# A change to a kernel

A Trainium2 kernel in raw Bass. Each change is traced through the code before it is run; then its result is given, and at the end why.

## The inputs

From the reference program:

~~~python
D_MODEL = 1024
BATCH = 1
SEQ = 256
DEPTH = 2
N_A = DEPTH // 2
N_B = DEPTH - N_A
HEAD_DIM = 64
CHUNK = 128
N_SG = 12
SG_WIDTH = N_SG * HEAD_DIM
DIL_PAIRS = ((128, 1), (512, 4), (2048, 16))
HEADS_PER_DIL = 4
N_DIL_HEADS = HEADS_PER_DIL * len(DIL_PAIRS)
DIL_Q_WIDTH = N_DIL_HEADS * HEAD_DIM
DIL_OUT_WIDTH = HEADS_PER_DIL * HEAD_DIM
N_MEM = 256
MEM_HEADS = 4
MEM_WIDTH = MEM_HEADS * HEAD_DIM
N_EXPERTS = 16
N_EXPERT_GROUPS = 4
EXPERTS_PER_GROUP = N_EXPERTS // N_EXPERT_GROUPS
TOP_K = 2
D_EXPERT = 1024
MOE_BLOCK = 128
ALPHA = (2 * DEPTH) ** 0.25
BETA = (8 * DEPTH) ** -0.25
LN_EPS = 1e-5
ATT_SCALE = 1.0 / math.sqrt(HEAD_DIM)
RET_HEADS = 8
RET_DK = 64
RET_DV = 128
RET_CHUNK = 128
RET_THETA = 10000.0
DSA_HEADS = 8
DSA_DIM = 64
ROT_DIM = DSA_DIM // 4
ROPE_THETA = 500000.0
IDX_HEADS = 4
IDX_DIM = 64
TOPK_MAX = 256
Q_BLOCK = 128
RWKV_HEADS = 8
RWKV_DIM = 64
DECAY_LORA = 64
AAA_LORA = 64
GATE_LORA = 128
RWKV_GN_EPS = 64e-5
D_FF = 2816
RMS_EPS = 1e-6
def setup_inputs(seed=0):
    out = dict(first_inputs(seed))
    for name, value in second_inputs(seed + 1).items():
        if name != "x":
            out[name + "_2"] = value
    return out
def setup_inputs(seed=0):
    import zlib
    import numpy as np
    out = dict(_drawn_inputs(seed))
    spreads = {}
    factors = {'sg_ln_g': 7.659,
     'sg_ln_b': 3.231,
     'norm_ffa_2': 2.7,
     'rwkv_w2_2': 8.0,
     'rwkv_a0_2': 2.848,
     'rwkv_k_k_2': 26.378,
     'rwkv_k_a_2': 5.21,
     'rwkv_ln_w_2': 16.819,
     'rwkv_ln_b_2': 23.986,
     'norm_ffb_2': 4.198,
     'norm_final_2': 22.842}
    for name, (base, spread) in spreads.items():
        noise = np.random.default_rng([zlib.crc32(name.encode()), seed]).standard_normal(out[name].shape)
        drawn = base * np.exp(spread * noise) if base else spread * noise
        out[name] = __import__('jax').numpy.asarray(drawn.astype(out[name].dtype))
    for name, factor in factors.items():
        out[name] = (out[name] * factor).astype(out[name].dtype)
    return out
~~~

## The kernel

This version passes the check below. Parts that the changes do not touch are left out, as marked.

~~~python
from contextlib import ExitStack
import math
import numpy as np
import concourse.bass as bass
from concourse import mybir
F32 = mybir.dt.float32
F32R = mybir.dt.float32r
I32 = mybir.dt.int32
ALU = mybir.AluOpType
ACT = mybir.ActivationFunctionType
AX = mybir.AxisListType
P = 128
D = 1024
KC = D // P
SEQ = 256
T = SEQ // P
LAYERS = 2
# ... lines 18 to 20 left out
DIL_HEADS, DIL_OUT = 12, 4
# ... lines 22 to 24 left out
EXPERTS, GROUPS = 16, 4
CAP = 64
# ... lines 27 to 37 left out
SCALE = 1.0 / math.sqrt(HD)
NEG = -1e30
PAD_LOW = -3e38
MARK = 3e38
# ... lines 42 to 46 left out
BANKS = 4
# ... lines 48 to 77 left out
def constants():
    f = np.float32
    i = np.arange(P)
    s, t = i[:, None], i[None, :]
    one = {}
    one["ident"] = np.eye(P, dtype=f)
# ... lines 84 to 90 stand in the diff
    one["reldist"] = (k - q).astype(f).reshape(P, -1)
    for d in DILATIONS:
        ok = (k <= q) & ((q - k) % d == 0) & ((q - k) // d <= DIL_WINDOW)
        one[f"dil{d}"] = np.where(ok, 0.0, NEG).astype(f).reshape(P, -1)
# ... lines 95 to 114 left out
    two["decay"] = dec.astype(f).reshape(P, -1)
    two["causal"] = np.where(k <= q, 0.0, NEG).astype(f).reshape(P, -1)
    for name, rot, theta in (("ret", HD, 10000.0), ("rot", ROT, 500000.0)):
        inv = (f(theta) ** (-np.arange(0, rot, 2, dtype=f) / f(rot))).astype(f)
        ang = (np.arange(SEQ, dtype=f)[:, None] * inv[None, :]).astype(f)
# ... lines 120 to 125 stand in the diff
        for name, v in part.items():
            at[name] = (n, n + v.shape[1])
            n += v.shape[1]
            cols.append(np.ascontiguousarray(v, f))
        out.append((at, np.ascontiguousarray(np.concatenate(cols, 1))))
    return out
class Counter:
    def __init__(self, semaphore, step=1, start=0):
        self.semaphore, self.step, self.n, self.base = semaphore, step, start, 0
    def value(self, n):
        v = n * self.step
        return v if isinstance(self.base, int) and self.base == 0 else self.base + v
    def next(self, k=1):
        self.n += k
        return self.value(self.n)
    def peek(self):
        return self.value(self.n + 1)
class Ring:
    def __init__(self, size):
        self.size, self.n, self.rounds = size, 0, 0
    def take(self):
        place, turn = self.n % self.size, self.n // self.size
        self.n += 1
        return place, turn
    def value(self, turn, step=1):
        v = turn * step
        return v if isinstance(self.rounds, int) and self.rounds == 0 else self.rounds * step + v
def build(nc, a, out, regions=("A", "moe0", "B", "moe1", "two"), layers_two=LAYERS):
    (c1_at, _), (c2_at, _) = constants()
    NC = max(max(v[1] for v in c1_at.values()), max(v[1] for v in c2_at.values()))
    with ExitStack() as ctx:
        def sb(name, shape, dt=F32):
            return ctx.enter_context(nc.sbuf_tensor(name, shape, dt))
        def sem(name):
            return ctx.enter_context(nc.semaphore(name))
# ... lines 161 to 166 left out
        X = sb("x_tok", [P, T, D])
        XT, XH = sb_twice("x_chan", [P, KC, SEQ])
        H, H_parts = sb_twice("h_tok", [P, T, D])
        GB = sb("norm_gain_bias", [P, 2, D])
        C = sb("tables", [P, NC + 512])
        ARENA = 21760
        W, W_parts = sb_twice("arena", [P, ARENA])
        ps = ctx.enter_context(nc.psum_tensor("psum", [P, 8, 512], F32))
# ... lines 175 to 192 left out
        def tab(at, name, *shape):
            lo, hi = at[name]
            v = C[:, lo:hi]
            if shape:
                v = v.rearrange("p (a b) -> p a b", b=shape[-1])
            return v
        ident = tab(c1_at, "ident")
        def stage_semaphores(tag, slots):
            return ([sem(f"piece_full{b}{tag}") for b in range(BANKS)],
# ... lines 202 to 208 stand in the diff
        s_full, s_free, s_slot, s_acc_full, s_acc_free, s_used, s_v2p, s_a2p, s_v2a, s_a2v = SEMS["A"]
        def use(semaphores):
            nonlocal s_full, s_free, s_slot, s_acc_full, s_acc_free, s_used, s_v2p, s_a2p, s_v2a, s_a2v
            s_full, s_free, s_slot, s_acc_full, s_acc_free, s_used, s_v2p, s_a2p, s_v2a, s_a2v = semaphores
        s_aj = sem("sum_job_used")
        s_result = sem("result_in_x")
        s_nb = sem("passes_known")
        s_hi, s_split = sem("high_parts"), sem("weights_split")
        s_gates = sem("gates_full")
        s_half = sem("expert_rows_used")
        s_x, s_root_known = sem("tokens_ready"), sem("token_roots")
        s_exp = sem("sparse_exponentials")
        s_factors = sem("dilated_factors_known")
        s_room = sem("arena_free_for_experts")
        s_routed = sem("channels_read_by_router")
# ... lines 224 to 230 stand in the diff
            def __init__(self, eng, name):
                self.e, self.name = eng, name
# ... lines 233 to 293 left out
            def high(self, in_h=False):
# ... lines 295 to 297 left out
                before = self.in_high.get(buf)
                self.in_high[buf] = self.jobs.n
                return buf, before
            def skip(self, k=1):
                self.pieces.n += k
            def take(self):
                return self.pieces.take()[0]
            def filled(self):
                return self.pieces.value((self.pieces.n - 1) // BANKS + 1)
            def emptied(self):
                return self.pieces.value((self.pieces.n - 1) // BANKS + 1)
            def read_out(self, n):
                return self.pieces.value(n // BANKS + 2)
# ... lines 311 to 318 left out
            def mm(self, *args, **kw):
                return nc.tensor.matmul(*args, **kw)
# ... lines 321 to 360 left out
        class Stream(Engine):
            before = None
# ... lines 363 to 376 left out
            def load(self, src, n, width):
                s, r = self.jobs.take()
                self.wait_slot(() if self.before is None else (s,))
                self.e.dma_start(ring[:, s, :n * width].rearrange("p (k n) -> p k n", n=width),
                                 src.rearrange("(k p) n -> p k n", p=P)).then_inc(s_slot[s], 16)
# ... lines 382 to 395 left out
        class Relay(Engine):
            def freed(self, jobs=1, pieces=1):
                for _ in range(pieces):
                    b, r = self.pieces.take()
                self.e.wait_ge(s_full[b], self.pieces.value(r + 1))
                self.jobs.n += jobs
                self.e.sem_inc(s_used, jobs)
            def pad(self):
# ... lines 404 to 406 left out
                if k:
                    b, r = (self.pieces.n - 1) % BANKS, (self.pieces.n - 1) // BANKS
                    self.e.wait_ge(s_full[b], self.pieces.value(r + 1))
                    self.jobs.n += k
                    self.e.sem_inc(s_used, k)
        class Lanes(Engine):
            def other_jobs(self, k):
                self.jobs.n += k
            def sync(self):
                self.e.drain()
            def pad(self, owner=False):
                while self.pieces.n % BANKS:
                    if owner:
                        b = self.take()
                        self.e.wait_ge(s_full[b], self.filled())
                        self.e.nop().then_inc(s_free[b], 1)
                    else:
# ... lines 424 to 436 stand in the diff
            elif len(shape) == 3:
                r = r.rearrange("p (a b c) -> p a b c", b=shape[1], c=shape[2])
            return r
# ... lines 440 to 446 left out
        CAT_L, X_L, MEM_H, MEM_L = (view(lo, KC, SEQ, of=W_parts) for lo in (3584, 5632, 0, 7680))
# ... lines 448 to 453 left out
        XG, PM, PG, PGT = lay(KC, P), lay(T, P), lay(T, P), lay(SEQ)
# ... lines 455 to 469 left out
        LSUM, MX, NMX, RCP = (tiny(DIL_HEADS, T) for _ in range(4))
        ST, MVAR, RSTD = tiny(T, 12, 6)[:, :, 0:4, :], tiny(T, 2), tiny(T)
        EPS, LNEPS, READY = tiny(1), tiny(1), tiny(1)
        SGB = tiny(N_SG)
        NORMS = (("ln1_g", 0), ("ln1_b", 0), ("ln1_g", 1), ("ln1_b", 1), ("ln2_g", 0), ("ln2_b", 0))
        NORM_COLS = tiny(len(NORMS) * KC)
        NORM_ROWS = sb("norm_rows", [len(NORMS) * KC, P])
# ... lines 477 to 485 stand in the diff
        LSE, LW = tiny(DIL_HEADS, T), tiny(DIL_HEADS, T)
        LM, LS4 = tiny(DIL_OUT, T), tiny(DIL_OUT, T)
        NPASS = sb("n_passes", [1, 1], I32)
        ones_t = tab(c1_at, "ones")
# ... lines 490 to 497 left out
        def flat(x):
            return x.rearrange("p a b -> p (a b)")
# ... lines 500 to 503 left out
        pe, v, s, g, sp = (Tensor(nc.tensor, "pe"), Lanes(nc.vector, "v"), Lanes(nc.scalar, "s"),
                           Relay(nc.gpsimd, "g"), Stream(nc.sync, "sp"))
# ... lines 506 to 508 left out
        def copy_channels(en, mine, dst, n_chunks, gain=None, bias=None):
            for i, c in enumerate(range(0, n_chunks, 2)):
# ... lines 511 to 516 left out
                for j in range(m):
                    src, o = ps[:, b, j * SEQ:(j + 1) * SEQ], dst[:, c + j, :]
                    if gain is not None:
# ... lines 520 to 522 left out
                        else:
                            last = nc.scalar.activation(o, src, ACT.Identity, scale=gain[:, c + j:c + j + 1],
                                                        bias=bias[:, c + j:c + j + 1])
                    elif mine:
                        last = nc.vector.tensor_copy(o, src)
# ... lines 528 to 537 stand in the diff
                        pe.e.wait_ge(s_free[b], pe.pieces.value((entry + i) // BANKS + 1))
                    for j in range(2):
                        c = 2 * i + j
                        last = nc.tensor.transpose(ps[:, b, j * SEQ + t * P:j * SEQ + (t + 1) * P],
                                                   src[:, t, c * P:(c + 1) * P], ident)
                    if t == T - 1:
                        last.then_inc(s_full[b], 1)
            return entry
        def chunk_ready(entry, k):
            if k % 2 == 0:
                pe.e.wait_ge(s_free[(entry + k // 2) % BANKS], pe.read_out(entry + k // 2))
        def pe_scores(heads, q, k, first_inc=None):
            for h in heads:
                b = pe.take()
                pe.e.wait_ge(s_free[b], pe.emptied())
# ... lines 553 to 558 left out
        def v_scores(heads, probs, bias=None, settle=True):
# ... lines 560 to 578 left out
            elif settle:
                for n in range(v.pieces.n - len(heads), v.pieces.n):
                    v.e.wait_ge(s_free[(n) % BANKS], v.read_out(n))
        def s_scores(heads, probs, bias=False):
            for h in heads:
                if bias:
# ... lines 585 to 587 left out
                    for t in range(T):
                        last = nc.scalar.activation(probs[:, h, t, :], BUF["scores"][:, i, t, :], ACT.Exp,
                                                    bias=NMX[:, h, t:t + 1], accum_out=LSUM[:, h, t:t + 1])
                    last.then_inc(s_a2v, 1)
                else:
# ... lines 593 to 595 left out
                    for t in range(T):
                        last = nc.scalar.activation(probs[:, h, t, :], ps[:, b, t * SEQ:(t + 1) * SEQ], ACT.Exp,
                                                    bias=NMX[:, h, t:t + 1], scale=SCALE,
# ... lines 599 to 607 left out
        def pe_values(heads, probs, val, out_head, first, final, bank0=4):
# ... lines 609 to 614 left out
            def values(h, i, n):
# ... lines 616 to 639 left out
        def v_norm(buf, n, eps, gain=None, bias=None):
# ... lines 641 to 678 left out
        def v_gain_and_bias(loads):
            v.e.wait_ge(s_load["gb"], 16 * loads)
            v.sync()
            for t in range(T):
                nc.vector.tensor_tensor(X[:, t, :], X[:, t, :], GB[:, 0, :], ALU.mult)
            v.sync()
            for t in range(T):
                nc.vector.tensor_tensor(X[:, t, :], X[:, t, :], GB[:, 1, :], ALU.add)
        def s_load_gb(gain, bias, n, wait=True):
# ... lines 688 to 738 left out
        def v_add_experts(l, between=None):
# ... lines 740 to 764 left out
        def pe_a():
# ... lines 766 to 768 left out
            mem, x = (MEM_H, MEM_L), (XH, X_L)
# ... lines 770 to 775 left out
            pe.e.wait_ge(s_free[done % BANKS], pe.read_out(done))
            for i in range(2 * SG // BLK):
# ... lines 778 to 782 left out
                if i == 1:
                    pe.e.wait_ge(s_load["sgw"], 32)
                    for i4 in range(2):
                        pe.transposes([(j * P, SGW[:, i4 * 4 + j, :], P, P) for j in range(4)])
                if i == 2:
                    pe.transposes([(j * P, SGW[:, 8 + j, :], P, P) for j in range(4)])
                    pe.e.wait_ge(s_load["norms"], 16 * len(NORMS))
# ... lines 790 to 793 left out
            pe.e.wait_ge(s_v2p, pe.c["v2p"].next())
            for i in range(3):
                b = pe.take()
                pe.e.wait_ge(s_free[b], pe.emptied())
# ... lines 798 to 802 left out
            pe.e.wait_ge(s_free[(q_piece) % BANKS], pe.read_out(q_piece))
# ... lines 804 to 806 left out
            pe.e.wait_ge(s_v2p, pe.c["v2p"].next())
            pe.to_channels(UG, 6)
            for n in range(3):
                pe.e.wait_ge(s_free[(pe.pieces.n - 1 - n) % BANKS], pe.read_out(pe.pieces.n - 1 - n))
            pe.e.wait_ge(s_acc_free, pe.c["accf"].peek())
# ... lines 812 to 814 left out
            for n in (pe.pieces.n - 2, pe.pieces.n - 1):
                pe.e.wait_ge(s_free[n % BANKS], pe.read_out(n))
# ... lines 817 to 825 stand in the diff
            copy_piece(s, MK[0])
            s_high(XH, None, 6)
# ... lines 828 to 844 left out
            s_part_high()
            s.skip(3)
# ... lines 847 to 852 stand in the diff
            s_root_table()
            s_part_high()
            s.skip(5)
        def v_a():
# ... lines 857 to 869 left out
            v.e.wait_ge(s_load["tables1"], 16)
# ... lines 871 to 889 left out
            v.e.wait_ge(s_load["gb"], 32)
# ... lines 891 to 910 left out
            nc.vector.nop().then_inc(s_v2p, 1)
# ... lines 912 to 916 left out
            nc.vector.tensor_tensor(CAT_L[:, 6:8, :], mem_out, f32(CAT_H[:, 6:8, :]), ALU.subtract).then_inc(s_acc_free, 1)
# ... lines 918 to 938 left out
        def sp_a():
            sp.blocks(a["w_mem_k"][0], 0, MEM_W)
            sp.e.wait_ge(s_load["mem"], 16)
            sp.blocks(a["w_mem_v"][0], 0, MEM_W)
            sp.blocks(a["w_in_a"], 0, (RAW - 2) * BLK)
            sp.e.dma_start(C[:, P:a["tables1"].shape[1]], a["tables1"][:, P:]).then_inc(s_load["tables1"], 16)
# ... lines 945 to 951 stand in the diff
            sp.blocks(a["w_in_a"], (RAW - 2) * BLK, 2 * SG + MEM_W)
# ... lines 953 to 958 left out
        def pe_score_pair(p, q, k):
            banks = []
            for _ in range(2):
                banks.append(pe.take())
                pe.e.wait_ge(s_free[banks[-1]], pe.emptied())
# ... lines 964 to 974 left out
        def pe_value_pair(p, turned, out, val, probs):
            for n in turned:
                pe.e.wait_ge(s_free[n % BANKS], pe.read_out(n))
# ... lines 978 to 981 left out
        def pe_b():
            pe.stage("B")
            entry = pe_turn_tokens(X)
# ... lines 985 to 990 left out
            pe.e.wait_ge(s_free[q_piece % BANKS], pe.read_out(q_piece))
# ... lines 992 to 1001 left out
            def values(p, turned):
# ... lines 1003 to 1055 left out
        def s_b():
# ... lines 1057 to 1060 left out
            gain, bias = norm_col("ln2_g", 0), norm_col("ln2_b", 0)
            for c in range(0, KC, 2):
                b = s.take()
                s.e.wait_ge(s_full[b], s.filled())
                for j in range(2):
                    last = nc.scalar.activation(XH[:, c + j, :], ps[:, b, j * SEQ:(j + 1) * SEQ], ACT.Identity,
                                                scale=gain[:, c + j:c + j + 1], bias=bias[:, c + j:c + j + 1])
# ... lines 1068 to 1125 left out
        def v_b():
# ... lines 1127 to 1241 left out
            nc.vector.tensor_tensor(flat(B_CAT_L[:, 2:4, :]), ps[:, 7, :], flat(f32(CAT_H[:, 2:4, :])),
                                    ALU.subtract).then_inc(s_acc_free, 1)
# ... lines 1244 to 1282 left out
            return {2: (None if l == 0 else 5, 4), 3: (2, 3)}.get(j, (None, None))
        def spare_loaded(l, i):
# ... lines 1285 to 1316 stand in the diff
                opened = [pe.take() for _ in range(2)]
                for b in opened:
                    pe.e.wait_ge(s_free[b], pe.emptied())
                return opened
            def step(j, opened, act, spares=(None, None)):
                rows = []
                for spare in spares:
# ... lines 1324 to 1327 left out
                    else:
                        pe.e.wait_ge(s_spare[spare], spare_loaded(l, spare))
# ... lines 1330 to 1341 left out
            def half_step(half, opened):
                rows = []
                for e in range(2):
                    slot = pe.job()
                    pe.e.wait_ge(s_slot[slot], pe.landed())
                    rows.append(COLUMN_ROWS[slot])
                for kk in range(2):
                    for e in range(2):
# ... lines 1350 to 1367 stand in the diff
                read(gathered[0])
                gate = two_pieces()
                step(0, gate, XG)
                return gate, gathered[1]
            def rest(begun, first=False):
                gate, second_half = begun
                up = two_pieces()
                step(0, up, XG)
                for j in range(1, 4):
                    if j == 2:
                        read(second_half)
                    step(j, gate, XG, (0, 1) if first and j == 3 else (None, None))
                    step(j, up, XG)
            def down(last=False, first=False):
                up_piece = pe.pieces.n - 2
                pe.e.wait_ge(s_v2p, pe.c["v2p"].next())
# ... lines 1384 to 1415 left out
                gate = begin(gathered)
                read_turned()
                for half in range(2):
                    read(down_piece + half)
# ... lines 1420 to 1432 stand in the diff
                    rest(down())
            loops(pe, l, later_pairs(pe), body)
            down(last=True)
        def s_moe(l):
            s.stage(f"moe{l}")
            s_stds()
            copy_channels(s, 0, XT, KC, norm_col("ln1_g", l), norm_col("ln1_b", l))
            s.e.wait_ge(s_v2a, s.c["v2a"].next())
# ... lines 1441 to 1447 stand in the diff
                nc.scalar.activation(dst, ps[:, b, 0:dst.shape[1]], ACT.Copy).then_inc(s_free[b], 1)
            def pair(last):
# ... lines 1450 to 1459 left out
                for t in range(T):
                    evict(PGT[:, t * P:(t + 1) * P])
                evict(YD[:, 0:512])
                if last:
# ... lines 1464 to 1470 stand in the diff
            s_load_gb(a["ln2_g"][l], a["ln2_b"][l], D, wait=False)
            def body(i):
# ... lines 1473 to 1476 left out
        def v_moe(l):
# ... lines 1478 to 1481 left out
            v_root_of(1)
            v_hat(1)
# ... lines 1484 to 1493 stand in the diff
            v.sync()
            def over_experts(x):
                return x.unsqueeze(2).broadcast_to([P, T, EXPERTS])
            nc.vector.tensor_tensor(LG[:, :, :], logits, over_experts(MX[:, 0, :]), ALU.subtract).then_inc(s_v2a, 1)
            v.sync()
            nc.vector.nop().then_inc(s_free[b], 1)
            v.e.wait_ge(s_a2v, v.c["a2v"].next())
            nc.vector.tensor_reduce(LSUM[:, 0, :], PR[:, :, :], AX.X, ALU.add)
# ... lines 1502 to 1511 stand in the diff
            nc.vector.tensor_tensor(TOP2[:, :, :], of[:, :, 0:2], of[:, :, 2:4], ALU.max)
            nc.vector.tensor_tensor(LOW2[:, :, :], of[:, :, 0:2], of[:, :, 2:4], ALU.min)
# ... lines 1514 to 1517 left out
            nc.vector.tensor_tensor(BEST[:, :], BEST[:, :], LOW2[:, :, 0], ALU.max)
            v.sync()
# ... lines 1520 to 1566 stand in the diff
                cols = bass.ds(pr * 2, 2)
                nc.vector.tensor_copy(POS2[:, :, :], PSEL[:, :, cols])
                nc.vector.tensor_copy(GT2[:, :, :], GATES[:, :, cols])
                v.sync()
                nc.vector.tensor_scalar(PSEL[:, :, cols], POS2[:, :, :], -float(CAP), None, ALU.add)
                for t in range(T):
                    for e in range(2):
                        last = nc.vector.tensor_scalar(PM[:, t, e * CAP:(e + 1) * CAP], iota, POS2[:, t, e:e + 1],
                                                       None, ALU.is_equal)
                return last
# ... lines 1577 to 1582 left out
            def evict(dst):
                b = v.take()
                v.e.wait_ge(s_full[b], v.filled())
                nc.vector.tensor_copy(dst, ps[:, b, :]).then_inc(s_free[b], 1)
            def pair(i, last):
# ... lines 1588 to 1590 left out
                else:
                    gates_in_places()
                    v.sync()
                    places(later_pair(v, i + 1)).then_inc(s_v2p, 1)
                v.skip(2)
                for half in range(2):
# ... lines 1597 to 1599 left out
                    v.e.wait_ge(s_free[gate % BANKS], v.read_out(gate))
# ... lines 1601 to 1604 left out
                if not last:
                    evict(flat(XG[:, 4:8, :]))
                v.skip(T + 1)
                if last:
# ... lines 1609 to 1615 stand in the diff
            nc.vector.tensor_reduce(CNT[:, 4:5], CNT[:, 1:SEQ // CAP], AX.X, ALU.add)
# ... lines 1617 to 1623 stand in the diff
                    pair(i * 2 + (1 + k), False)
            loops(v, l, later_pairs(v), body)
# ... lines 1626 to 1632 stand in the diff
                    g.jobs.n += ring_jobs
                    if ring_jobs:
# ... lines 1635 to 1660 left out
        def sp_moe(l):
            sp.stage(f"moe{l}")
            used, old = sp.before
            def rows_of_expert(w, e, j, pr):
                src = a[w][l, bass.ds(pr * 2 + e, 1), j * 2 * P:(j + 1) * 2 * P, :]
                sp.e.lower_val(src.offset * 4)
                return src.rearrange("o (p k) n -> p (o k) n", p=P)
            def one(w, e, j, pr):
                sl, r = sp.jobs.take()
                src = rows_of_expert(w, e, j, pr)
                sp.wait_slot()
                sp.e.dma_start(EXPERT_ROWS[sl], src).then_inc(s_slot[sl], 16)
# ... lines 1673 to 1681 left out
            def spare(i, w, e, j):
                sp.e.dma_start(spare_rows(l)[i], rows_of_expert(w, e, j, 0)).then_inc(s_spare[i], 16)
            def spare_half(i, half, w, e, j):
                src = rows_of_expert(w, e, j, 0)[:, :, half * 512:(half + 1) * 512]
                sp.e.dma_start(spare_rows(l)[i][half], src).then_inc(s_spare[i], 16)
# ... lines 1687 to 1708 left out
            else:
# ... lines 1710 to 1714 left out
                sp.e.wait_ge(SEMS["B"][3], 1)
                first_turns(SLOTS + 1)
                sp.e.wait_ge(SEMS["B"][3], 2)
# ... lines 1718 to 1720 left out
            spare(0, "w_gate", 0, 3)
            spare(1, "w_gate", 1, 3)
            if l == 0:
# ... lines 1724 to 1737 stand in the diff
                sp.enter(f"moe{l}", (i, 1))
                for k in range(2):
# ... lines 1740 to 1743 left out
            for half in range(2):
                for e in range(2 * PAIRS - 2, 2 * PAIRS):
                    sl, r = sp.jobs.take()
                    src = a["w_down"][l, e, 3 * 2 * P:4 * 2 * P, half * 512:(half + 1) * 512]
                    sp.wait_slot()
                    sp.e.dma_start(COLUMN_ROWS[sl], src.rearrange("(p k) n -> p k n", p=P)).then_inc(s_slot[sl], 16)
# ... lines 1750 to 1775 left out
        IS, RL, WORKD, MASK = lay(T, SEQ), lay(T, SEQ), lay(T, SEQ), lay(T, SEQ)
# ... lines 1777 to 1804 left out
        def v_rms(between=None):
# ... lines 1806 to 1812 left out
        def s_rate(t):
# ... lines 1814 to 1816 left out
            nc.scalar.activation(RSTD[:, t:t + 1], SS[:, t:t + 1], ACT.Sqrt, bias=EPS[:, :],
                                 scale=1.0 / D).then_inc(s_root_known, 1)
# ... lines 1819 to 1823 left out
        def s_part_high(in_h=False):
            sl = s.job()
            buf, before = s.high(in_h)
# ... lines 1827 to 1853 left out
        def pe_tok(act, entry=None, first_inc=None, late=None):
# ... lines 1855 to 1876 left out
        def pe_chan(act, entry=None):
# ... lines 1878 to 1887 left out
        def s_high(dst, gain, n_chunks=KC, first=0):
# ... lines 1889 to 1895 left out
        def v_low(dst, high, gain, n_chunks=KC, first=0):
# ... lines 1897 to 1965 left out
        def s_ffn(gain, ahead=None):
# ... lines 1967 to 1988 left out
        def v_ffn(gain, ahead=None):
# ... lines 1990 to 2464 left out
        def pe_headsum(src, n_chunks=4):
# ... lines 2466 to 3143 left out
    (_, tables1), (_, tables2) = constants()
# ... lines 3145 to 3162 left out
~~~

## The check

Each version is built for the chip and then run in the instruction-level simulator with its race detector on. The run must end, and the outputs must be finite and agree with the reference within bounds. A version can fail by a data race, a semaphore race, a deadlock, NaN or inf, wrong values, a read of memory that it has not written, or a refusal by the build. The simulator fills memory that was never written with NaN and refuses most reads of bytes that still belong to an earlier tile.

## Change 1, to the kernel above

~~~diff
--- before.py
+++ after.py
@@ -84,7 +84,7 @@
     one["before"] = (s < t).astype(f)
     one["ones"] = np.ones((P, P), f)
     one["zeros"] = np.zeros((P, P), f)
-    one["iota"] = np.broadcast_to(np.arange(CAP, dtype=f), (P, CAP))
+    one["iota"] = np.broadcast_to(np.arange(CAP, dtype=f) + 1, (P, CAP))
     one["causal_qp"] = (s <= t).astype(f)
     q = (i[:, None, None] + P * np.arange(T)[None, :, None])
     k = np.arange(SEQ)[None, None, :]
@@ -120,6 +120,8 @@
         for fn, g in (("cos", np.cos), ("sin", np.sin)):
             v = g(ang.astype(np.float64)).astype(f).reshape(T, P, rot // 2).transpose(1, 0, 2)
             two[f"{name}_{fn}"] = v.reshape(P, -1)
+    row, col = i[:, None], np.arange(EXPERTS)[None, :]
+    one["group_sum"] = np.where(row < 96, row % 32 == col, row - 112 == col).astype(f)
     out = []
     for part in (one, two):
         at, n, cols = {}, 0, []
@@ -202,7 +204,8 @@
                     [sem(f"piece_free{b}{tag}") for b in range(BANKS)],
                     [sem(f"slot_loaded{s}{tag}") for s in range(slots)],
                     sem("acc_full" + tag), sem("acc_free" + tag), sem("slots_used" + tag),
-                    sem("vector_to_tensor" + tag), sem("scalar_to_tensor" + tag),
+                    sem("vector_to_tensor" + tag),
+                    sem(("expert_counts" if "moe" in tag else "scalar_to_tensor") + tag),
                     sem("vector_to_scalar" + tag), sem("scalar_to_vector" + tag))
         RING_OF = {"A": RAW, "moe0": EXPERT_SLOTS, "B": RAW, "moe1": EXPERT_SLOTS, "two": RAW}
         SEMS = {r: stage_semaphores("_" + r, slots) for r, slots in RING_OF.items()}
@@ -224,7 +227,7 @@
         s_gained = sem("gain_and_bias_read")
         s_spare = [sem(f"spare_rows_loaded{i}") for i in range(SPARES)]
         s_load = {n: sem(f"loaded_{n}") for n in
-                  ("norms", "x", "mem", "tables1", "tables2", "ident", "sgw", "router", "brouter", "gb", "rows", "lora", "w0")}
+                  ("norms", "x", "mem", "tables1", "tables2", "ident", "sgw", "router", "route_bias_cols", "gb", "rows", "lora", "w0")}
         s_out = sem("stored")
         block = ctx.enter_context(nc.Block())
         class Engine:
@@ -424,13 +427,13 @@
                         self.skip()
                 while self.jobs.n % self.jobs.size:
                     self.jobs.n += 1
-        small = sb("small", [P, 1152])
+        small = sb("small", [P, 1200])
         tiny_at = [0]
         def tiny(*shape):
             size = int(np.prod(shape))
             lo = tiny_at[0]
             tiny_at[0] += size
-            assert tiny_at[0] <= 1152
+            assert tiny_at[0] <= 1200
             r = small[:, lo:lo + size]
             if len(shape) == 2:
                 r = r.rearrange("p (a b) -> p a b", b=shape[1])
@@ -477,9 +480,12 @@
         TOP2, LOW2, BEST = tiny(T * GROUPS, 2), tiny(T * GROUPS, 2), tiny(T * GROUPS)
         SGBR = sb("sg_bias_rows", [N_SG, P])
         WR = sb("router_weights", [P, KC, EXPERTS])
+        WR_FLAT = WR.rearrange("p k n -> p (k n)")
+        LOGIT_PARTS = sb("logit_parts", [P, SEQ])
         BR = tiny(EXPERTS)
         LG, PR, SEL, E01, GATES, POS, PSEL = (tiny(T, EXPERTS) for _ in range(7))
-        GSUM, PAIR = tiny(T, 12), tiny(T, 4)
+        GSUM, PAIR, TOP_GROUP = tiny(T, 12), tiny(T, 4), tiny(T, 8)
+        GATHER_COLS = tiny(LAYERS * 2, KC)
         WORK, WORK2, TOP = tiny(T, 24), tiny(T, 24), tiny(T, 8)
         CNT = tiny(8)
         POS2, GT2 = tiny(T, 2), tiny(T, 2)
@@ -528,10 +534,12 @@
                     else:
                         last = nc.scalar.activation(o, src, ACT.Copy)
                 last.then_inc(s_free[b], 1)
-        def pe_turn_tokens(src=H, ready=None):
+        def pe_turn_tokens(src=H, ready=None, between=None):
             entry = pe.pieces.n
             banks = [pe.take() for _ in range(KC // 2)]
             for t in range(T):
+                if t and between is not None:
+                    between()
                 pe.e.wait_ge(ready or s_v2p, pe.c["x" if ready else "v2p"].next())
                 for i, b in enumerate(banks):
                     if t == 0:
@@ -817,9 +825,8 @@
         def s_a():
             s.e.dma_start(C[:, 0:P], a["tables1"][:, 0:P]).then_inc(s_load["ident"], 16)
             s.e.dma_start(H[:, :, :], a["mem"].rearrange("(t p) n -> p t n", p=P)).then_inc(s_load["mem"], 16)
+            s.e.dma_start(X[:, :, :], a["x"].rearrange("(t p) n -> p t n", p=P)).then_inc(s_load["x"], 16)
             s_part_high()
-            s.e.wait_ge(s_load["mem"], 16)
-            s.e.dma_start(X[:, :, :], a["x"].rearrange("(t p) n -> p t n", p=P)).then_inc(s_load["x"], 16)
             s_high(MEM_H, None)
             s_part_high()
             s_part_high()
@@ -847,6 +854,10 @@
             s_scores(MH, PRB)
             copy_piece(s, MV[1])
             s_values(MH)
+            for i in range(LAYERS):
+                for j, x in enumerate((a["ln1_g"], a["ln1_b"])):
+                    s.e.dma_start(GATHER_COLS[:, 2 * i + j, :].rearrange("p (j k) -> p j k", k=2),
+                                  x[i].rearrange("(j q k) -> q j k", q=P, k=2)).then_inc(s_load["route_bias_cols"], 16)
             s_load_gb(a["ln1_g"][0], a["ln1_b"][0], D)
             s_high(CAT_H, None, 6)
             s_part_high()
@@ -945,7 +956,7 @@
             sp.e.dma_start(SGW[:, :, :], a["sg_w"].rearrange("g p q -> p g q")).then_inc(s_load["sgw"], 16)
             sp.e.dma_start(SGBR[:, :], a["sg_b"]).then_inc(s_load["sgw"], 16)
             sp.e.dma_start(WR[:, :, :], a["w_router"].rearrange("(k p) n -> p k n", p=P)).then_inc(s_load["router"], 16)
-            sp.e.dma_start(BR[:, :], a["b_router"].partition_broadcast(P)).then_inc(s_load["brouter"], 16)
+            sp.e.dma_start(BR[:, :], a["b_router"].partition_broadcast(P)).then_inc(s_load["route_bias_cols"], 16)
             for i, (name, l) in enumerate(NORMS):
                 sp.e.dma_start(NORM_ROWS[i * KC:(i + 1) * KC, :], a[name][l:l + 1, :].rearrange("o (c p) -> (o c) p", p=P))\
                     .then_inc(s_load["norms"], 16)
@@ -1285,32 +1296,47 @@
             return {4: (32, 48)[l], 5: 16}.get(i, 16 * (l + 1))
         def pe_moe(l):
             pe.stage(f"moe{l}")
-            entry = pe_turn_tokens(X)
             pe.e.wait_ge(s_load["router"], 16)
             pe.e.wait_ge(s_load["tables1"], 16)
+            pe.e.wait_ge(s_acc_free, pe.c["accf"].next())
+            accumulators = [4, 5, 6, 7]
+            def clear(n):
+                for _ in range(n):
+                    pe.mm(ps[:, accumulators.pop(0), :], tab(c1_at, "zeros"), C[:, 0:512], start=True, stop=True)
+            def keep_busy(n):
+                b = pe.pieces.n % BANKS
+                pe.e.wait_ge(s_free[b], pe.pieces.value(pe.pieces.n // BANKS + 1))
+                for _ in range(n):
+                    pe.mm(ps[:, b, :], ident, C[:, 0:512], start=True, stop=True)
+            clear((1, 3)[l])
+            entry = pe_turn_tokens(X, between=lambda: clear((2, 1)[l]))
+            clear(len(accumulators))
             b = pe.take()
             pe.e.wait_ge(s_free[b], pe.emptied())
-            for t in range(T):
-                for k in range(KC):
-                    if t == 0:
-                        chunk_ready(entry, k)
-                    last = pe.mm(ps[:, b, t * EXPERTS:(t + 1) * EXPERTS], XT[:, k, t * P:(t + 1) * P], WR[:, k, :],
-                                 start=(k == 0), stop=(k == KC - 1))
+            for k in range(KC):
+                group = k % 4
+                cols = EXPERTS * (k - 1 if group == 3 else k)
+                chunk_ready(entry, k)
+                last = pe.mm(ps[32 * group:32 * group + 32, b, 256:512], WR_FLAT[:, cols:cols + 32], XT[:, k, :],
+                             start=(k < 4), stop=(k >= 4))
+            last.then_inc(s_routed, 1)
+            pe.e.wait_ge(s_v2p, pe.c["v2p"].next())
+            for t in range(T):
+                last = pe.mm(ps[:, b, t * EXPERTS:(t + 1) * EXPERTS], LOGIT_PARTS[:, t * P:(t + 1) * P],
+                             tab(c1_at, "group_sum"), start=True, stop=True)
             last.then_inc(s_full[b], 1)
-            pe.e.wait_ge(s_acc_free, pe.c["accf"].next())
-            zeros = tab(c1_at, "zeros")
-            for i in range(4):
-                last = pe.mm(ps[:, 4 + i, :], zeros, flat(XT[:, 0:2, :]), start=True, stop=True)
-            last.then_inc(s_routed, 1)
+            keep_busy(7)
             pe.e.wait_ge(s_v2p, pe.c["v2p"].next())
             b = pe.take()
             pe.e.wait_ge(s_free[b], pe.emptied())
             before = tab(c1_at, "before")
             pe.mm(ps[:, b, 0:16], before, E01[:, 0, :], start=True, stop=True)
             pe.mm(ps[:, b, 16:32], ones_t, E01[:, 0, :], start=True, stop=False)
-            pe.mm(ps[:, b, 16:32], before, E01[:, 1, :], start=False, stop=True)
-            pe.mm(ps[:, b, 32:48], ones_t, E01[:, 0, :], start=True, stop=False)
-            pe.mm(ps[:, b, 32:48], ones_t, E01[:, 1, :], start=False, stop=True).then_inc(s_full[b], 1)
+            pe.mm(ps[:, b, 16:32], before, E01[:, 1, :], start=False, stop=True).then_inc(s_full[b], 1)
+            b = pe.take()
+            pe.e.wait_ge(s_free[b], pe.emptied())
+            pe.mm(ps[:, b, 0:16], ones_t, E01[:, 0, :], start=True, stop=False)
+            pe.mm(ps[:, b, 0:16], ones_t, E01[:, 1, :], start=False, stop=True).then_inc(s_full[b], 1)
             def pair_rows(x, k):
                 return x.rearrange("p (j q k) -> p j k q", q=P, k=2)[:, k // 2, k % 2, :]
             def two_pieces():
@@ -1350,18 +1376,15 @@
                         last = pe.mm(ps[e * CAP:(e + 1) * CAP, opened[half], :], HT[:, 6 + kk, e * CAP:(e + 1) * CAP],
                                      rows[e][:, kk, :], start=False, stop=(kk == 1))
                 last.then_inc(s_full[opened[half]], 1)
-            def gather(i, piece=None):
-                if piece is None:
-                    pe.take()
-                    piece = pe.pieces.n - 1
-                b = piece % BANKS
-                pe.e.wait_ge(s_free[b], pe.pieces.value(piece // BANKS + 1))
+            def gather(i):
+                b = pe.take()
+                pe.e.wait_ge(s_free[b], pe.emptied())
                 for kk in range(4):
                     for t in range(T):
                         last = pe.mm(ps[:, b, kk * P:(kk + 1) * P], pair_rows(X[:, t, :], i * 4 + kk), PM[:, t, :],
                                      start=(t == 0), stop=(t == T - 1))
                 last.then_inc(s_full[b], 1)
-                return piece
+                return pe.pieces.n - 1
             def read(piece):
                 pe.e.wait_ge(s_free[piece % BANKS], pe.read_out(piece))
             def begin(gathered):
@@ -1420,13 +1443,9 @@
                     for t in range(T):
                         scatter(t, half)
                 return gate
+            keep_busy(2)
             pe.e.wait_ge(s_v2p, pe.c["v2p"].next())
-            first_half = gather(0)
-            pe.take()
-            second_half = pe.pieces.n - 1
-            begun = begin([first_half, second_half])
-            gather(1, second_half)
-            rest(begun, True)
+            rest(begin([gather(0), gather(1)]), True)
             rest(down(first=True))
             def body(i):
                 for _ in range(2):
@@ -1441,7 +1460,7 @@
             nc.scalar.activation(flat(PR), flat(LG), ACT.Exp).then_inc(s_a2v, 1)
             if l == 0:
                 s_load_rows()
-            s.skip(2)
+            s.skip(3)
             def evict(dst):
                 b = s.take()
                 s.e.wait_ge(s_full[b], s.filled())
@@ -1464,7 +1483,14 @@
                     evict(YD[:, 512:1024])
                 else:
                     s.skip()
-            evict(flat(XG[:, 0:4, :]))
+            b = s.take()
+            s.e.wait_ge(s_load["route_bias_cols"], 16 + 16 * 2 * LAYERS)
+            s.e.wait_ge(s_full[b], s.filled())
+            for k in range(4):
+                gain, bias = (GATHER_COLS[:, 2 * l + x, k:k + 1] for x in range(2))
+                last = nc.scalar.activation(XG[:, k, :], ps[:, b, k * P:(k + 1) * P], ACT.Identity,
+                                            scale=gain, bias=bias)
+            last.then_inc(s_free[b], 1)
             s.skip()
             pair(False)
             s.e.wait_ge(s_full[(s.pieces.n - 1) % BANKS], s.filled())
@@ -1484,10 +1510,11 @@
             copy_channels(v, 1, XT, KC, norm_col("ln1_g", l), norm_col("ln1_b", l))
             nc.vector.memset(GSUM[:, :, :], PAD_LOW)
             nc.vector.memset(WORK2[:, :, :], PAD_LOW)
-            v_gain_and_bias(4 + 4 * l)
-            v.sync()
-            nc.vector.nop().then_inc(s_gained, 1)
+            nc.vector.memset(TOP_GROUP[:, :, :], PAD_LOW)
+            v.sync()
             b = v.take()
+            v.e.wait_ge(s_routed, l + 1)
+            nc.vector.tensor_copy(LOGIT_PARTS[:, :], ps[:, b, 256:512]).then_inc(s_v2p, 1)
             v.e.wait_ge(s_full[b], v.filled())
             logits = ps[:, b, 0:T * EXPERTS].rearrange("p (t n) -> p t n", t=T)
             nc.vector.tensor_reduce(MX[:, 0, :], logits, AX.X, ALU.max)
@@ -1502,10 +1529,9 @@
             v.sync()
             nc.vector.reciprocal(RCP[:, 0, :], LSUM[:, 0, :])
             v.sync()
-            nc.vector.tensor_tensor(PR[:, :, :], PR[:, :, :], over_experts(RCP[:, 0, :]), ALU.mult)
-            v.sync()
-            v.e.wait_ge(s_load["brouter"], 16)
-            nc.vector.tensor_tensor(SEL[:, :, :], PR[:, :, :], BR.unsqueeze(1).broadcast_to([P, T, EXPERTS]), ALU.add)
+            v.e.wait_ge(s_load["route_bias_cols"], 16 + 16 * 2 * LAYERS)
+            for t in range(T):
+                nc.vector.scalar_tensor_tensor(SEL[:, t, :], PR[:, t, :], RCP[:, 0, t:t + 1], BR[:, :], ALU.mult, ALU.add)
             v.sync()
             of = SEL.rearrange("p t (g j) -> p (t g) j", g=GROUPS)
             gs = GSUM[:, :, 0:GROUPS]
@@ -1520,47 +1546,35 @@
             nc.vector.tensor_tensor(gs, BEST.rearrange("p (t g) -> p t g", t=T),
                                     LOW2[:, :, 1].rearrange("p (t g) -> p t g", t=T), ALU.max)
             v.sync()
-            def mark_best(values, n, best, out):
-                for t in range(T):
-                    nc.vector.max(TOP[:, t, :], values[:, t, :])
-                v.sync()
-                nc.vector.memset(TOP[:, :, best:8], PAD_LOW)
-                v.sync()
-                for t in range(T):
-                    nc.vector.match_replace(WORK[:, t, 0:n + 8], TOP[:, t, :], values[:, t, :], MARK)
-                v.sync()
-                return nc.vector.tensor_scalar(out, WORK[:, :, 0:n], MARK, None, ALU.is_equal)
-            mark_best(GSUM, GROUPS, 1, PAIR[:, :, :])
+            nc.vector.tensor_reduce(TOP_GROUP[:, :, 0], gs, AX.X, ALU.max)
+            v.sync()
+            for t in range(T):
+                nc.vector.match_replace(WORK[:, t, 0:GROUPS + 8], TOP_GROUP[:, t, :], GSUM[:, t, :], MARK)
+            v.sync()
+            nc.vector.tensor_scalar(PAIR[:, :, :], WORK[:, :, 0:GROUPS], MARK, -2 * NEG, ALU.is_equal, ALU.mult)
             v.sync()
             w2 = WORK2[:, :, 0:EXPERTS].rearrange("p t (g j) -> p t g j", g=GROUPS)
             sel = SEL.rearrange("p t (g j) -> p t g j", g=GROUPS)
-            in_best = PAIR.unsqueeze(3).broadcast_to([P, T, GROUPS, EXPERTS // GROUPS])
-            for t in range(T):
-                nc.vector.tensor_tensor(w2[:, t], sel[:, t], in_best[:, t], ALU.mult)
-            v.sync()
-            nc.vector.tensor_scalar(PAIR[:, :, :], PAIR[:, :, :], -NEG, NEG, ALU.mult, ALU.add)
-            v.sync()
-            for t in range(T):
-                nc.vector.tensor_tensor(w2[:, t], w2[:, t], in_best[:, t], ALU.add)
-            v.sync()
-            mark_best(WORK2, EXPERTS, 2, E01[:, :, :]).then_inc(s_v2p, 1)
+            room = PAIR.unsqueeze(3).broadcast_to([P, T, GROUPS, EXPERTS // GROUPS])
+            for t in range(T):
+                nc.vector.scalar_tensor_tensor(w2[:, t], room[:, t], NEG, sel[:, t], ALU.add, ALU.min)
+            v.sync()
+            for t in range(T):
+                nc.vector.max(TOP[:, t, :], WORK2[:, t, :])
+            v.sync()
+            nc.vector.memset(TOP[:, :, 2:8], PAD_LOW)
+            v.sync()
+            for t in range(T):
+                nc.vector.match_replace(WORK[:, t, :], TOP[:, t, :], WORK2[:, t, :], MARK)
+            v.sync()
+            nc.vector.tensor_scalar(E01[:, :, :], WORK[:, :, 0:EXPERTS], MARK, None, ALU.is_equal).then_inc(s_v2p, 1)
+            nc.vector.tensor_tensor(PR[:, :, :], PR[:, :, :], over_experts(RCP[:, 0, :]), ALU.mult)
             v.sync()
             nc.vector.tensor_tensor(GATES[:, :, :], PR[:, :, :], E01[:, :, :], ALU.mult)
-            nc.vector.tensor_scalar(POS[:, :, :], E01[:, :, :], 1e4, -1e4, ALU.mult, ALU.add)
-            v.sync()
-            nc.vector.tensor_reduce(LSUM[:, 0, :], GATES[:, :, :], AX.X, ALU.add)
-            v.sync()
-            nc.vector.reciprocal(RCP[:, 0, :], LSUM[:, 0, :])
-            v.sync()
-            for t in range(T):
-                nc.vector.tensor_scalar(GATES[:, t, :], GATES[:, t, :], RCP[:, 0, t:t + 1], None, ALU.mult)
             b = v.take()
             v.e.wait_ge(s_full[b], v.filled())
-            nc.vector.tensor_tensor(PSEL[:, :, :], ps[:, b, 0:32].rearrange("p (t n) -> p t n", t=T),
-                                    E01[:, :, :], ALU.mult)
-            nc.vector.tensor_reduce(CNT[:, 0:1], ps[:, b, 32:48], AX.X, ALU.max).then_inc(s_free[b], 1)
-            v.sync()
-            nc.vector.tensor_tensor(PSEL[:, :, :], PSEL[:, :, :], POS[:, :, :], ALU.add)
+            nc.vector.scalar_tensor_tensor(PSEL[:, :, :], ps[:, b, 0:32].rearrange("p (t n) -> p t n", t=T), 1.0,
+                                           E01[:, :, :], ALU.add, ALU.mult).then_inc(s_free[b], 1)
             v.sync()
             iota = tab(c1_at, "iota")
             def places(pr):
@@ -1609,7 +1623,24 @@
                     v.skip()
                 else:
                     evict(YD[:, 512:1024])
-            places(0).then_inc(s_v2p, 1)
+            for t in range(T):
+                for x in range(2):
+                    last = nc.vector.tensor_scalar(PM[:, t, x * CAP:(x + 1) * CAP], iota, PSEL[:, t, x:x + 1],
+                                                   None, ALU.is_equal)
+            last.then_inc(s_v2p, 1)
+            nc.vector.tensor_reduce(LSUM[:, 0, :], GATES[:, :, :], AX.X, ALU.add)
+            nc.vector.tensor_copy(POS2[:, :, :], PSEL[:, :, 0:2])
+            v.sync()
+            nc.vector.reciprocal(RCP[:, 0, :], LSUM[:, 0, :])
+            nc.vector.tensor_scalar(PSEL[:, :, 0:2], POS2[:, :, :], -float(CAP), None, ALU.add)
+            v.sync()
+            for t in range(T):
+                nc.vector.tensor_scalar(GATES[:, t, :], GATES[:, t, :], RCP[:, 0, t:t + 1], None, ALU.mult)
+            b = v.take()
+            v.e.wait_ge(s_full[b], v.filled())
+            nc.vector.tensor_reduce(CNT[:, 0:1], ps[:, b, 0:16], AX.X, ALU.max).then_inc(s_free[b], 1)
+            v.sync()
+            nc.vector.tensor_copy(GT2[:, :, :], GATES[:, :, 0:2])
             for m in range(1, SEQ // CAP):
                 nc.vector.tensor_scalar(CNT[:, m:m + 1], CNT[:, 0:1], float(m * CAP), None, ALU.is_gt)
             v.sync()
@@ -1617,7 +1648,17 @@
             v.sync()
             nc.vector.tensor_copy(NPASS[0:1, 0:1], CNT[0:1, 4:5]).then_inc(s_nb, 1)
             v.skip()
-            evict(flat(XG[:, 4:8, :]))
+            b = v.take()
+            v.e.wait_ge(s_load["route_bias_cols"], 16 + 16 * 2 * LAYERS)
+            v.e.wait_ge(s_full[b], v.filled())
+            for k in range(4):
+                gain, bias = (GATHER_COLS[:, 2 * l + x, 4 + k:5 + k] for x in range(2))
+                last = nc.vector.tensor_scalar(XG[:, 4 + k, :], ps[:, b, k * P:(k + 1) * P], gain, bias,
+                                               ALU.mult, ALU.add)
+            last.then_inc(s_free[b], 1)
+            v_gain_and_bias(4 + 4 * l)
+            v.sync()
+            nc.vector.nop().then_inc(s_gained, 1)
             pair(0, False)
             def body(i):
                 for k in range(2):
@@ -1626,7 +1667,7 @@
             pair(PAIRS - 1, True)
         def g_moe(l):
             g.stage(f"moe{l}")
-            g.skip(6 + 2)
+            g.skip(7 + 2)
             def steps_done(n, ring_jobs=2):
                 for _ in range(n):
                     g.e.wait_ge(s_half, g.c["half"].next())
@@ -1724,14 +1765,15 @@
                 spare_half(4, 1, "w_down", 1, 2)
             for sl in range(SLOTS + 4, EXPERT_SLOTS - 1):
                 first_turn(sl)
-            sp.e.wait_ge(s_gained, l + 1)
-            spare(3, "w_down", 1, 3)
             sp.e.wait_ge(s_routed, l + 1)
             first_turn(EXPERT_SLOTS - 1)
             for j in (1, 2):
                 for e, i in enumerate(down_spares(l, j)):
                     if i is None:
                         one("w_down", e, j, 0)
+                if j == 1:
+                    sp.e.wait_ge(s_gained, l + 1)
+                    spare(3, "w_down", 1, 3)
             gate_and_up(1)
             steps = later_pairs(sp)
             with sp.e.Fori(0, steps) as i:
~~~

### Trace

1. Hunks in order.
 - Tables: `iota` becomes 1..64; `group_sum` [128,16] joins tables1.
 - Names: one semaphore string per moe stage; `brouter` becomes `route_bias_cols`.
 - Memory: `small` 1152→1200; adds `WR_FLAT`, `LOGIT_PARTS` [P,256], `TOP_GROUP`, `GATHER_COLS`.
 - `pe_turn_tokens` gains `between`. In `s_a`, the X load moves up and four `GATHER_COLS` DMAs are added.
 - `pe_moe`: early clears of banks 4-7, router in four column tiles, `keep_busy`, counts in their own piece, plain gathers.
 - `s_moe`: `skip(3)` and an affine eviction of XG. `v_moe`: part copy, shorter selection, first placement moved up, gain and bias moved after the gather.
 - `g_moe`: skips 9. `sp_moe`: `spare(3)` and its `s_gained` wait move later.

2. Do the tiny columns fit? `TOP_GROUP` is 2·8=16 and `GATHER_COLS` is 4·8=32, together 48, exactly 1200−1152. Other growth is 1 KiB for `LOGIT_PARTS`, 192 bytes for `small`, and at most 64 bytes of table. The left-out allocations prevent a total.

3. Are the shared load counts right? `BR` gives 16 and four column DMAs give 64, so 80. Both readers and the BR reader wait `16 + 16 * 2 * LAYERS` = 80. No wait uses a partial total, so DMA completion order does not matter.
 `GATHER_COLS` column 2j+k at partition q takes channel 256j+2q+k. `pair_rows` chunk k selects `[k // 2, k % 2]` of the same split. Chunk 5 is j=2, k=1 in both.

4. Does dropping the `mem` wait expose X? The DMA writes X while H receives `mem`; the buffers differ. The scalar work that follows reads PSUM behind piece waits, and in `s_part_high` the weight ring behind its slot wait. X's readers use `s_load["x"]`, which still receives its 16.

5. Router arithmetic.
 - k=0: columns 0:32 to partitions 0:32. Rows 0..15 are chunk 0; rows 16..31 mix chunk 1 weights with chunk 0 data.
 - k=3: cols=32, so rows 112..127 are chunk 3.
 - k=7: cols=96, columns 96:128, inside 128; its wanted rows are again 112..127.
 `group_sum` is one at row%32==col below 96 and at row−112==col above. Each unwanted row meets zero and is finite. All 128 rows of `LOGIT_PARTS` are written.
 Does a later start destroy another partial? Starts k=0..3 each cover one quadrant. The Trainium skill's PSUM page says the clear covers bank × quadrants written. Thus k=4 adds to k=0. Starts at partitions 0/32/64/96 are legal column tiles.

6. Router handoff. The k=7 matmul increments `s_routed`; VectorE waits `l + 1`, copies columns 256:512 and increments `s_v2p`. PE waits that before writing columns 0:32 of the bank. The skill's TensorE page says matmuls complete in program order, so the single increment covers all eight. The `s_v2p` sequence is two token halves, parts, E01, places on both sides.

7. Early clears. For l=0 the clears are 1, 2, then 1; for l=1 they are 3, 1, then 0. Four banks each time. The operand C[:, 0:512] is ident, before, ones, zeros, 4·128 columns, behind the `ident` and `tables1` waits and finite. Can the earlier `s_acc_free` wait block? The printed vector code from the channel copies to E01 contains no such increment; the earlier signal's line is left out, and no printed cycle results.

8. Piece ledger, BANKS=4. Turn 0-3, router 4, positions 5, counts 6, gathers 7 and 8.
 - Scalar: four in the copies, skip 3, takes 7, skips 8.
 - Vector: takes 4, 5, 6, skips 7, takes 8.
 - GpSimd skips 7+2=9.
 `keep_busy(7)` targets bank 1 and waits value 5//4+1=2, exactly what piece 5's `emptied()` waits; piece 1 must be read first. `keep_busy(2)` targets bank 3 with value 2, as for piece 7. Nobody reads either until the real piece signals full, and the real data start with start=True. Gather 8 uses bank 0 after router piece 4 is released. Gate pieces 9 and 10 need banks 1 and 2, released by the positions and counts reads. A deadlock from the odd offset is not seen: indices remain consecutive and all engines agree.

9. Selection. `TOP_GROUP` holds the maximum and seven PAD_LOW; GSUM has eight pads to absorb them. PAIR becomes 2e30 or 0; adding NEG gives 1e30 or −1e30, and min with SEL keeps the best group's scores. WORK2 has 16+8 columns, and six PAD_LOW values match pads. Hence two experts are marked. Syncs separate each dependent write and read. RCP feeds SEL through a [P,1] scalar, and the later PR multiply still uses it before its replacement.

10. Positions. PSEL=(rank+1)·E01. Rank 0 matches iota 1, rank 63 matches 64, unselected 0 matches none. After −64, rank 64 gives 1, while unselected gives −64. `POS2` copies the first pair before PSEL is lowered, with a sync between. The stt has one PSUM tensor, which is legal. `GT2` is copied after GATES scaling and a sync. CNT reads ones·E0 + ones·E1, accumulated in its own bank, before NPASS.

11. Moved affine. The gather of normalised X selects one token per slot; scale and bias on eviction equal the old order. An empty slot now holds bias instead of 0, but its gate place is zero and the values are finite.
 Is X changed while PE reads it? Vector waits `s_full` of gather 8 before `v_gain_and_bias`; that completion covers gather 7 too. The next placement signal follows those writes and their sync, so later gathers see finished X.

12. GB and XT reuse. `s_gained` is after both GB reads and a sync; `spare(3)` still waits it. Its later position follows the `s_routed` wait, `first_turn(EXPERT_SLOTS - 1)` and the j=1 down loads, while it supplies j=3. `first_turn(EXPERT_SLOTS - 1)` waits `s_routed`, now after every XT read; the clears no longer read XT. The destination definitions are left out, but the semaphore name is `channels_read_by_router`. The scalar ln2 GB load follows a pair-0 output, whose down step needs a vector signal issued after the GB reads. `s_load_rows` has a left-out body and supports no finding.

13. The riskiest access is the in-place gain on X after the gathers. It is closed by `v.e.wait_ge(s_full[b], v.filled())` on piece 8. Quadrant starts and the new piece count also close. The residue is the left-out allocations, row destinations and loop helpers. The forecast is a pass.

Verdict before the run: it passes the check (chance of passing: 80 in 100).

### Result

The version deadlocked.

~~~text
DeadlockException: Deadlock detected!
simulate(): machine quiescent with 12 timeline(s) still parked — deadlock:
  Core 0: PE waits for ACT, ACT waits for PE.
  The program has branches, so an instruction said to be still to come may never run.
  Core 0: PE is stuck at I-1062 (EventSemaphore, just before kernel.py:323): piece_free3_moe0 (Sem127) is 3 and must be >= 4. ACT I-20048 (Activation, kernel.py:1467) would add 1, but comes 6 instructions after I-20036, where ACT is stuck; 10 more instructions would add to it.
  Core 0: ACT is stuck at I-20036 (Activation, kernel.py:1473): piece_full1_moe0 (Sem121) is 2 and must be >= 3. PE I-1120 (Matmult, kernel.py:323) would add 1, but comes 52 instructions after I-1062, where PE is stuck; 11 more instructions would add to it.
  Core 0: DVE is s
~~~

## Trying a fix

PE waits for `piece_free3_moe0` to reach 4 while it is 3; ACT waits for `piece_full1_moe0` to reach 3 while it is 2. ACT's wait is for gate piece 9, which PE has not finished. The separate counts piece moves the gates to 9 and 10 and the up pieces to 11 and 12. `two_pieces` takes both before `emptied()` computes either wait, so bank 3 gets 12//4+1=4. Piece 11 needs 11//4+1=3, which the opening credit and the releases of 3 and 7 supply. Value 4 needs piece 11's own release. Even starts kept both pieces in one round. Each wait must use its own piece number. Repairing `two_pieces` also covers pieces 19 and 20; at the other printed take sites each wait uses its own piece number.

~~~diff
--- before.py
+++ after.py
@@ -1342,6 +1342,6 @@
             def two_pieces():
                 opened = [pe.take() for _ in range(2)]
-                for b in opened:
-                    pe.e.wait_ge(s_free[b], pe.emptied())
+                for n in (pe.pieces.n - 2, pe.pieces.n - 1):
+                    pe.e.wait_ge(s_free[n % BANKS], pe.pieces.value(n // BANKS + 1))
                 return opened
             def step(j, opened, act, spares=(None, None)):
~~~

Piece 11 now waits for 3 on bank 3, and piece 12 still waits for 4 on bank 0, after gather 8 is released. Pairs that share a round keep their old values, and no piece count or space changes. Each bank is still reused only after its previous piece is released. The remaining risk is a left-out `down`, padding or loop line that also assumes an even start, or a numerical fault the deadlock hid. A pass is likely. Chance of passing: 82 in 100.

The patched version passed the check.

The passing run confirms that the per-piece counts end the deadlock and that no other fault stops this check; the patched version was not run on a chip. The patch cures the fault and keeps the whole change, and piece 11 still waits for piece 7's release. The try's "pieces 19 and 20" rests partly on left-out lines of `down`. The printed lines show no second place to mend.

## Why change 1 failed

The rule comes from the code: `emptied()` computes `(self.pieces.n - 1) // BANKS + 1` from the last piece taken, so after two takes it is right for both only when they share a round of four. Before the change the prologue used eight pieces, so the first pairs started even and could not straddle a round. A chip would hang too: by the code, the awaited increment depends on work behind the wait.

The trace in hindsight. The forecast was wrong. Step 8 counted the nine prologue pieces correctly, then stopped at "Gate pieces 9 and 10 need banks 1 and 2" and closed with "indices remain consecutive and all engines agree". Agreement between engines was taken as enough; the helper that turns an index into a wait count was never evaluated for the next pair, `up = two_pieces()` in `rest`.

The takes and the waits are printed, and the start credit follows from piece 0, whose wait already asks for 1. So the hang could be found by reading alone.

Step 13 repeated the error by listing "the new piece count" among the things that close. The patched version keeps that count and passes: the odd start was harmless in itself, and the shared wait count was the part to test.

To carry over. When a change adds or removes a piece before code that takes several pieces and then waits with a count taken from the last one, evaluate that count for each piece of the first group that crosses a ring round.
